# A change to a kernel

A Trainium2 kernel in raw Bass. Each change is traced through the code before it is run; then its result is given, and at the end why.

## The inputs

From the reference program:

~~~python
D_MODEL = 1024
BATCH = 1
SEQ = 256
DEPTH = 2
HEAD_DIM = 64
MOBA_HEADS = 8
SB_HEADS = 8
MOBA_WIDTH = MOBA_HEADS * HEAD_DIM
SB_WIDTH = SB_HEADS * HEAD_DIM
ATTN_IN = 3 * (MOBA_WIDTH + SB_WIDTH)
ATTN_OUT = MOBA_WIDTH + SB_WIDTH
MOBA_BLOCK = 256
MOBA_TOPK = 3
MOBA_Q_CHUNK = 32
SB_Q_BLOCK = 128
ROPE_THETA = 500000.0
ROPE_DIMS = HEAD_DIM // 4
GDN_HEADS = 8
GDN_HEAD_DIM = 128
GDN_WIDTH = GDN_HEADS * GDN_HEAD_DIM
GDN_IN = 4 * GDN_WIDTH + 2 * GDN_HEADS
GDN_CONV = 4
GDN_CHUNK = 64
FFN_HIDDEN = -(-8 * D_MODEL // (3 * 256)) * 256
N_EVEN = (DEPTH + 1) // 2
N_ODD = DEPTH // 2
EPS = 1e-6
CTX_LEN = 256
GRID_W = 64
D_FF = 2816
N_MOD = 9
D_MIX = 1024
F_GROUPS = 4
F_GROUP_DIM = 64
F_W = F_GROUPS * F_GROUP_DIM
CONV_HEADS = 4
CONV_HEAD_DIM = 64
CONV_W = CONV_HEADS * CONV_HEAD_DIM
CONV_K = 3
MLA_HEADS = 8
QK_NOPE = 64
QK_ROPE = 32
V_DIM = 64
Q_LORA = 384
KV_LORA = 256
MLA_OUT = MLA_HEADS * V_DIM
ROPE_BASE = 10000.0
AXIS_ROPE = QK_ROPE // 2
Q_BLOCK = 128
def setup_inputs(seed=0):
    out = dict(first_inputs(seed))
    for name, value in second_inputs(seed + 1).items():
        if name != "x":
            out[name + "_2"] = value
    return out
def setup_inputs(seed=0):
    import zlib
    import numpy as np
    out = dict(_drawn_inputs(seed))
    spreads = {}
    factors = {'norm_mix_g': 2.749,
     'gdn_norm_g': 4.95,
     'ctx_2': 3.817,
     'ffn1_norm_2': 8.0,
     'mix_norm_2': 5.676,
     'q_norm_2': 38.927,
     'kv_norm_2': 41.057,
     'ffn2_norm_2': 42.153,
     'final_norm_2': 8.129}
    for name, (base, spread) in spreads.items():
        noise = np.random.default_rng([zlib.crc32(name.encode()), seed]).standard_normal(out[name].shape)
        drawn = base * np.exp(spread * noise) if base else spread * noise
        out[name] = jnp.asarray(drawn.astype(out[name].dtype))
    for name, factor in factors.items():
        out[name] = (out[name] * factor).astype(out[name].dtype)
    return out
~~~

## The kernel

This version passes the check below. Parts that the changes do not touch are left out, as marked.

~~~python
from contextlib import ExitStack
import numpy as np
import concourse.bass as bass
from concourse import mybir
F32 = mybir.dt.float32
F32R = mybir.dt.float32r
I32 = mybir.dt.int32
ACT = mybir.ActivationFunctionType
ALU = mybir.AluOpType
AX_X = mybir.AxisListType.X
P = 128
D = 1024
KD = D // P
T = 256
# ... lines 15 to 18 left out
HEADS = 8
# ... lines 20 to 35 left out
W = T + 2
# ... lines 37 to 109 left out
    at, tables, start = {}, [], 0
# ... lines 111 to 128 left out
    at = vector_columns()
# ... lines 130 to 138 left out
    at = {}
# ... lines 140 to 146 left out
    def __init__(self, kind, weight, kt, n, tokens, row0=0, offsets=None, stride=BODY * P, loads=None, **more):
        self.kind, self.weight, self.kt, self.n, self.tokens = kind, weight, kt, n, tokens
# ... lines 149 to 164 left out
        for to, col, n in lin.pieces(j):
# ... lines 166 to 168 left out
    st = [("setup",), ("modulation", "first", 0, FIRST_UNITS)]
# ... lines 170 to 215 left out
WIDES = ((4, "attention", 6), (8, "attention", 7), (20, "delta", 7), (24, "delta", 7))
# ... lines 217 to 222 left out
    for unit0, count, first, last in HOSTS:
# ... lines 224 to 298 left out
def build(nc, dram, out, stages):
# ... lines 300 to 303 left out
    with ExitStack() as stack:
# ... lines 305 to 318 left out
        ada_raw = sb("ada_raw", [P, 2, D])
# ... lines 320 to 324 left out
        cond_rows = sb("cond_rows", [P, 2, D])
# ... lines 326 to 330 left out
        sq = sb("sq", [P, 2, 2 * T])
        rstd = sb("rstd", [P, 2 * T])
        tmp = sb("tmp", [P, 4, T])
# ... lines 334 to 336 left out
        def at(name, kib, shape, dt=F32):
            offset = (base + 63) // 64 * 64 + int(kib * 1024)
            size = int(np.prod(shape[1:])) * 4
            assert offset + size <= limit, (name, offset + size - limit)
            return nc.alloc_sbuf_tensor_at(name, shape, dt, offset=offset)
# ... lines 342 to 366 left out
        gates = at("gates", 35, [P, 8, 2, HEADS])
        z_conv = at("z_conv", 45.75, [P, 2, T])
        qk_first = at("qk_first", 50.125, [P, 6, 2 * T])
        qk_last = at("qk_last", 36, [P, 2, 2 * T])
        inv_l = at("inv_l", 37, [P, 2, 4, P])
        inv_m = at("inv_m", 41, [P, 2, 4, P])
        inv_x = at("inv_x", 45, [P, 2, 4, P])
        inv_y = at("inv_y", 49, [P, 2, 4, P])
# ... lines 375 to 385 stand in the diff
        r_in = at("r_in", 47, [P, 2, 2, P])
        state = at("state", 53, [P, 2, 2, P])
        o_sq = sq
        o_r = tmp
        proj2 = at("proj2", 0, [P, 14, 2 * T])
        lat_hi = at("lat_hi", 28, [P, 5, 2 * T], F32R)
# ... lines 392 to 402 left out
        ps = stack.enter_context(nc.psum_tensor("ps", [P, 8, 2 * T], F32))
# ... lines 404 to 409 left out
        def const(name, k=None):
            a, n = const_at[name]
            return consts[:, a:a + n] if k is None else consts[:, a + k * T:a + (k + 1) * T]
        ident, ones = const("ident"), const("ones")
# ... lines 414 to 427 left out
        s_evac = sem("tile_result_taken")
# ... lines 429 to 447 left out
        def event(name):
            if name not in done:
                done[name] = sem(name)
            return done[name]
# ... lines 452 to 456 left out
        def link(eng, ins, who):
            steps[who][1] += 1
            ins.then_inc(steps[who][0], 1)
            eng.wait_ge(*steps[who])
        def spread(a, n):
            return a.unsqueeze(1).to_broadcast([P, n, a.shape[-1]])
        def hidden_column(n):
            return 240 if n == T else 0
        def tiles_before(st):
            i = next(n for n, s in enumerate(stages) if s is st)
            return sum(s.n for s in stages[:i] if isinstance(s, Linear))
# ... lines 468 to 476 left out
        def scaled_place(feeds, c):
            to = feeds[1]
# ... lines 479 to 489 left out
        def wide_products(pe, n, k):
            i = KD * n + k
            bank = WIDES[n][2]
            pe.wait_ge(s_wide[i % 2], 16 * (i // 2 + 1))
            if k == 0 and any(w[2] == bank for w in WIDES[:n]):
                columns_before(pe, 4 + max(w[0] for w in WIDES[:n] if w[2] == bank))
            for j in range(4):
                last = nc.tensor.matmul(ps[32 * j:32 * j + 32, bank, :], cond_wide[:, k, :],
                                        wide_one[i % 2][:, HALF * j:HALF * (j + 1)], start=(k == 0), stop=(k == KD - 1))
            last.then_inc(event("modulation_rows_multiplied"), 1)
# ... lines 500 to 508 left out
        def wide_columns(dve, n):
            unit0, _, bank = WIDES[n]
# ... lines 511 to 524 left out
        def attention_tensor(pe, st):
            mm, tr = nc.tensor.matmul, nc.tensor.transpose
            wide_products(pe, 0, 0)
            pe.wait_ge(s_evac, tiles_before(st))
# ... lines 529 to 531 left out
            for n, j in enumerate((0, 4, 2, 6)):
                mm(ps[:, 2 + n, :], const("swap"), blk(j, 2), start=True, stop=True).then_inc(event("rotated"), 1)
# ... lines 534 to 541 left out
            def scores(u):
                r, q, k = rows_of(u)
                q, k = blk(q), blk(k)
                bank = ps[:, u % 2, :]
# ... lines 546 to 556 left out
            def middle(u):
                bank = ps[:, 2 + u % 2, :]
# ... lines 559 to 572 left out
            def values(u):
# ... lines 574 to 581 left out
                bank = ps[r, 4 + (u // 2) % 2, :]
# ... lines 583 to 607 left out
        def attention_scalar(act, st):
# ... lines 609 to 612 left out
            nc.scalar.activation(rstd[:, context], rstd[:, context], ACT.Exp, scale=-0.5).then_inc(event("context_rstd"), 1)
# ... lines 614 to 628 left out
            def out_weights(u):
# ... lines 630 to 632 left out
                else:
                    act.wait_ge(event("log_weights"), u - 7)
                    nc.scalar.activation(pt[:, u % 2], scn[:, u % 2], ACT.Exp).then_inc(event("weights_out"), 1)
# ... lines 636 to 650 left out
        def attention_vector(dve, st):
            V = nc.vector
            def roped(n):
                j = ROPE_ORDER[n]
                bank = 2 + (0, 2, 1, 3)[j // 2]
                dve.wait_ge(event("rotated"), bank - 1)
# ... lines 657 to 661 left out
            def front(u):
# ... lines 663 to 667 left out
                s, bank = sc[:, u % 3], ps[:, u % 2, 0:3 * P]
# ... lines 669 to 673 left out
                else:
                    V.tensor_scalar(s, bank, SCALE, None, ALU.mult).then_inc(event("scores_scaled"), 1)
            def probabilities(u):
# ... lines 677 to 682 left out
                else:
                    link(dve, V.scalar_tensor_tensor(out=p, in0=s, scalar=0.0, in1=p, op0=ALU.max, op1=ALU.add), "dve")
                    V.tensor_tensor(p, p, const("valid"), ALU.mult).then_inc(event("probs"), 1)
            def log_weights(u):
                dve.wait_ge(event("middle"), u + 1)
                dve.wait_ge(event("sb_masked"), u - 7)
                V.tensor_tensor(scn[:, u % 2], scn[:, u % 2], ps[:, 2 + u % 2, 0:3 * P], ALU.subtract).then_inc(event("log_weights"), 1)
# ... lines 690 to 692 left out
            for i in range(19):
# ... lines 694 to 702 left out
                if i >= 4 and i % 2 == 0:
                    b = (i - 4) // 2
                    dve.wait_ge(event("att_hi"), b + 1)
                    V.tensor_tensor(h_one[0][1][:, b, 0:T], ps[:, 4 + b % 2, 0:T], h_one[0][0][:, b, 0:T].bitcast(F32), ALU.subtract).then_inc(s_h, 1)
# ... lines 707 to 709 left out
        def attention_gpsimd(pool, st):
# ... lines 711 to 714 left out
            for u in range(8, 16):
                pool.wait_ge(event("scores_scaled"), u + 1)
                if u >= 10:
                    pool.wait_ge(event("weights_out"), u - 1)
                nc.gpsimd.tensor_tensor(scn[:, u % 2], sc[:, u % 3], const("invalid"), ALU.add).then_inc(event("sb_masked"), 1)
        def head_t(kind, h, c=None):
            b = blk(8 * kind + h)
# ... lines 722 to 750 stand in the diff
                pe.wait_ge(event("merge_bx_copied"), n + 1)
                if level > 1:
                    pe.wait_ge(event("inverse_turned_copied"), (G * 5 + level - 2) * 2 + s + 1)
                for m in range(4):
                    if level < 6:
                        last = mm(ps[:, 2 + s, m * P:(m + 1) * P], inv_y[:, s, m], inv_t[:, s, m], start=True, stop=True)
                    else:
                        last = mm(ps[:, 4 + s, m * P:(m + 1) * P], inv_t[:, s, m], inv_y[:, s, m], start=True, stop=True)
                last.then_inc(event("merge_xbx"), 1)
            def turn_inverse(G, level, s):
                for m in range(4):
                    last = tr(ps[:, 4 + s, m * P:(m + 1) * P], inv_x[:, s, m], ident)
                last.then_inc(event("inverse_turned"), 1)
            def turn(gr, s):
                pe.wait_ge(event("merged"), 14 * (gr // 2) + 14)
                for m in range(4):
                    tr(ps[:, 4 * s, m * P:(m + 1) * P], head_t(2, 2 * gr + m // 2, m % 2), ident)
                for i in range(2):
                    last = tr(ps[:, 4 * s + 1, i * P:(i + 1) * P], head_t(1, 2 * gr + i, 0), ident)
                last.then_inc(event("kv_turned"), 1)
# ... lines 771 to 777 stand in the diff
                for i in range(2):
                    last = mm(ps[:, 4 * s + 2, i * P:(i + 1) * P], kn[:, s, i], v_new[:, s, 2 * i], start=True, stop=True)
                last.then_inc(event("state_made"), 1)
            def keys_by_state(gr, s):
                pe.wait_ge(event("state_copied"), gr + 1)
                for i in range(2):
                    last = mm(ps[:, 4 * s + 2, i * P:(i + 1) * P], head_t(1, 2 * gr + i, 1), state[:, s, i], start=True, stop=True)
                last.then_inc(event("k_state"), 1)
            def second_values(gr, s):
                pe.wait_ge(event("second_rhs"), gr + 1)
                for i in range(2):
                    last = mm(ps[:, 4 * s + 2, T + i * P:T + (i + 1) * P], inv_y[:, s, 2 * i + 1], r_in[:, s, i], start=True, stop=True)
                last.then_inc(event("second_values"), 1)
            def outputs(gr, s):
                pe.wait_ge(event("second_values_copied"), gr + 1)
                for i in range(2):
                    o = ps[:, 4 * s, i * T:(i + 1) * T]
                    mm(o[:, 0:P], v_new[:, s, 2 * i], att_t[:, s, 2 * i], start=True, stop=True)
                    mm(o[:, P:T], v_new[:, s, 2 * i + 1], att_t[:, s, 2 * i + 1], start=True, stop=False)
                    last = mm(o[:, P:T], state[:, s, i], q_g[:, s, i], start=False, stop=True)
                last.then_inc(event("delta_out"), 1)
            def output_sums(gr, s):
                pe.wait_ge(event("delta_squared"), gr + 1)
                mm(ps[:, 4 * s + 1, :], ones, o_sq[:, s], start=True, stop=True).then_inc(event("delta_sums"), 1)
            for G in range(2):
# ... lines 803 to 825 stand in the diff
        def delta_step_tensor(pe, lin, t):
            mm = nc.tensor.matmul
            if lin.kind == "delta_in" and t >= 5 and t % 2 and t < 20:
                j = (t - 5) // 2
                pe.wait_ge(event("qk_squared"), j + 1)
                if j >= 2:
                    pe.wait_ge(event("qk_sums_taken"), j - 1)
                mm(ps[:, 4 + j % 2, :], ones, sq[:, j % 2], start=True, stop=True).then_inc(event("qk_sums"), 1)
            if lin.kind == "delta_in" and t == 1:
                pe.wait_ge(event("gate_blocks"), 1)
                for k in range(NT):
                    last = nc.tensor.transpose(ps[:, 6, k * P:(k + 1) * P], proj[:, 32 * T + k * P:32 * T + (k + 1) * P], ident)
                last.then_inc(event("ab_turned"), 1)
            if lin.kind == "delta_gate" and t == 2:
# ... lines 840 to 842 left out
                mm(ps[:, 6, T + 16:T + 32], ones, g, start=True, stop=True).then_inc(event("g_summed"), 1)
        def delta_squares(pool, lin):
            for j in range(8):
# ... lines 846 to 848 left out
                nc.gpsimd.tensor_tensor(sq[:, j % 2], blk(2 * j, 2), blk(2 * j, 2), ALU.mult).then_inc(event("qk_squared"), 1)
        def delta_step_scalar(act, lin, t):
# ... lines 851 to 860 left out
            if t == 0:
# ... lines 862 to 864 left out
                A(gates[:, 2], gates[:, 2], ACT.Exp, scale=-1.0).then_inc(event("gate_powers"), 1)
                A(gates[:, 3], gates[:, 1], ACT.Exp, scale=-1.0).then_inc(event("beta_powers"), 1)
                A(gates[:, 4, 0], heads_c[:, 0], ACT.Exp)
            if t == 1:
                act.wait_ge(event("gate_powers"), 1)
                A(gates[:, 2], gates[:, 2], ACT.Ln, bias=1.0).then_inc(event("gate_logs"), 1)
            for j in order[slice(*{1: (0, 3), 2: (3, 6), 3: (6, 8)}.get(t, (0, 0)))]:
                act.wait_ge(event("qk_sums_taken"), j + 1)
                A(qk_r(j), qk_r(j), ACT.Ln, bias=const("eps")).then_inc(event("qk_logs"), 1)
            if t == 4:
                act.wait_ge(event("g_cumulated"), 1)
                A(gates[:, 2], gates[:, 1], ACT.Exp)
                A(gates[:, 4], gates[:, 0], ACT.Exp).then_inc(event("gate_exps"), 1)
            for i in range(*{4: (0, 2), 5: (2, 4), 6: (4, 6), 7: (6, 8)}.get(t, (0, 0))):
                act.wait_ge(event("qk_logs"), i + 1)
                A(qk_r(order[i]), qk_r(order[i]), ACT.Exp, scale=-0.5).then_inc(event("qk_rstd"), 1)
        def qk_normed(dve, i):
            j = (0, 4, 1, 5, 2, 6, 3, 7)[i]
            dve.wait_ge(event("qk_rstd"), i + 1)
            nc.vector.scalar_tensor_tensor(out=blk(2 * j, 2), in0=blk(2 * j, 2), scalar=GD ** -0.5 if j < 4 else 1.0, in1=qk_r(j),
                                           op0=ALU.mult, op1=ALU.mult).then_inc(event("qk_normed"), 1)
        def delta_step_vector(dve, lin, t):
            V = nc.vector
            if lin.kind == "delta_in" and t == 2:
                dve.wait_ge(event("ab_turned"), 1)
                for k in range(NT):
                    V.tensor_tensor(gates[:, 0, k], ps[:, 6, k * P + P - 16:k * P + P - 8], heads_c[:, 1], ALU.add)
                    last = V.tensor_copy(gates[:, 1, k], ps[:, 6, k * P + P - 8:(k + 1) * P])
                last.then_inc(event("ab_copied"), 1)
            if lin.kind == "delta_gate" and t == 2:
                dve.wait_ge(event("gate_logs"), 1)
                dve.wait_ge(event("beta_powers"), 1)
                V.tensor_scalar(gates[:, 3], gates[:, 3], 1.0, None, ALU.add).then_inc(event("beta_sums"), 1)
                link(dve, V.scalar_tensor_tensor(out=gates[:, 5], in0=gates[:, 0], scalar=0.0, in1=gates[:, 2], op0=ALU.max, op1=ALU.add), "dve")
                for k in range(NT):
                    last = V.scalar_tensor_tensor(out=gates[:, 6, k], in0=gates[:, 5, k], scalar=-1.0, in1=gates[:, 4, 0], op0=ALU.mult, op1=ALU.mult)
                last.then_inc(event("g_ready"), 1)
                dve.wait_ge(event("beta_sums"), 1)
                V.reciprocal(gates[:, 3], gates[:, 3]).then_inc(event("beta_ready"), 1)
            if lin.kind == "delta_gate" and t == 3:
                flat = lambda n: gates[:, n].rearrange("p c h -> p (c h)")
# ... lines 906 to 911 stand in the diff
        def delta_scalar(act, st, split):
            A = nc.scalar.activation
            act.wait_ge(event("gate_blocks"), 9)
# ... lines 915 to 932 stand in the diff
                    if G == 0 and level < 5:
                        split(stages[stages.index(st) + 1], level - 1)
                groups = ((0, 2 * G), (1, 2 * G + 1))
                wide_copied(act, 2 + G)
                for s, gr in groups:
                    act.wait_ge(event("delta_out"), gr + 1)
                    A(o_sq[:, s], ps[:, 4 * s, :], ACT.Square).then_inc(event("delta_squared"), 1)
                for s, gr in groups:
                    act.wait_ge(event("delta_sums"), gr + 1)
                    last = A(rstd_of(s), ps[:, 4 * s + 1, :], ACT.Ln, scale=1.0 / GD, bias=const("eps"))
                link(act, last, "act")
                for s, gr in groups:
                    A(rstd_of(s), rstd_of(s), ACT.Exp, scale=-0.5).then_inc(event("delta_rstd"), 1)
                for s, gr in groups:
                    act.wait_ge(event("delta_gated"), gr + 1)
# ... lines 948 to 985 stand in the diff
                v, bank = (inv_x, 2 + s) if level < 6 else (inv_y, 4 + s)
# ... lines 987 to 1004 stand in the diff
            def second_rhs(gr, s):
                dve.wait_ge(event("k_state"), gr + 1)
                for i in range(2):
                    h = 2 * gr + i
                    last = V.scalar_tensor_tensor(out=r_in[:, s, i], in0=ps[:, 4 * s + 2, i * P:(i + 1) * P], scalar=gates[:, 5, 1, h:h + 1],
                                                  in1=vn[:, s, 2 * i + 1], op0=ALU.mult, op1=ALU.add)
                link(dve, last, "dve")
                for i in range(2):
                    h = 2 * gr + i
                    last = V.tensor_scalar(r_in[:, s, i], r_in[:, s, i], gates[:, 3, 1, h:h + 1], None, ALU.mult)
                last.then_inc(event("second_rhs"), 1)
            def second_copied(gr, s):
                dve.wait_ge(event("second_values"), gr + 1)
                V.tensor_copy(new_values(s)[:, :, 1], ps[:, 4 * s + 2, T:2 * T].rearrange("p (m n) -> p m n", m=2)).then_inc(event("second_values_copied"), 1)
            def gated(gr, s):
# ... lines 1020 to 1022 left out
                link(dve, V.scalar_tensor_tensor(out=o_sq[:, s], in0=ps[:, 4 * s, :], scalar=g, in1=rstd_of(s), op0=ALU.mult, op1=ALU.mult), "dve")
                V.tensor_tensor(o_sq[:, s], o_sq[:, s], blk(24 + 2 * gr, 2), ALU.mult).then_inc(event("delta_gated"), 1)
            def gated_lo(gr, s):
                dve.wait_ge(event("delta_hi"), gr + 1)
                V.tensor_tensor(h_one[0][1][:, 2 * gr:2 * gr + 2, 0:T], o_sq[:, s].rearrange("p (b n) -> p b n", b=2),
                                h_one[0][0][:, 2 * gr:2 * gr + 2, 0:T].bitcast(F32), ALU.subtract).then_inc(s_h, 2)
# ... lines 1029 to 1060 stand in the diff
            return 0 if st[1] == 0 else 1
        def mixer_block(lin, j):
            return MIXER_STEPS[lin.weight[1]]["order"][lin.more["first"] + j]
        def mixer_step_tensor(pe, lin, t):
            mm = nc.tensor.matmul
            layer = lin.weight[1]
            at_, n_s, g0 = MIXER_STEPS[layer], 2 - layer, lin.g0 - lin.more["first"]
            if t == at_["q_sums"]:
                pe.wait_ge(event("latents_added"), 3 * layer + 2)
                mm(ps[:, 7, 0:n_s * T], ones, ssq[:, 0:n_s * T], start=True, stop=True).then_inc(event("latent_sums"), 1)
            if t == at_["kv_sums"]:
                pe.wait_ge(event("latents_added"), 3 * layer + 3)
                mm(ps[:, 6, :], ones, rstd[:], start=True, stop=True).then_inc(event("latent_sums"), 1)
            if t in at_["features"]:
# ... lines 1075 to 1078 left out
                pe.wait_ge(s_evac, g0 + at_["f"] + f + 1)
# ... lines 1080 to 1085 left out
            if t == at_["turn"]:
                pe.wait_ge(s_evac, g0 + at_["kr"] + 1)
                pe.wait_ge(event("latent_rstd"), 2 * layer + 1)
                mm(ps[:, 7, 0:T], const("swap2"), proj2[:, 13, 0:T], start=True, stop=True).then_inc(event("k_rotated"), 1)
# ... lines 1090 to 1111 left out
        def mixer_step_scalar(act, lin, t):
# ... lines 1113 to 1116 left out
            if t in latent_squares(layer):
                e = latent_squares(layer).index(t)
                n = n_s * T if e < 3 else 2 * T
                act.wait_ge(s_evac, g0 + t + 1)
                if e >= 2:
                    act.wait_ge(event("latents_added"), 3 * layer + (2 if e == 4 else 1))
                nc.scalar.activation(sq[:, e % 2, 0:n], proj2[:, at_["order"][t], 0:n], ACT.Square).then_inc(event("latents_squared"), 1)
# ... lines 1124 to 1130 left out
            for n, width, r, bank, count in sums:
                nc.scalar.activation(r[:, 0:n], r[:, 0:n], ACT.Exp, scale=-0.5).then_inc(event("latent_rstd"), 1)
# ... lines 1133 to 1138 left out
        def latent_hi(act, layer, k):
# ... lines 1140 to 1142 left out
            nc.scalar.copy(lat_hi[:, dst, cols(c)], tmp[:, n % 4]).then_inc(event("latent_hi"), 1)
        def mixer_scalar(act, st):
            layer, n_s = st[1], 2 - st[1]
            hi = mixed_rows(st)[0]
            act.wait_ge(s_tile, tiles_before(st))
# ... lines 1148 to 1165 left out
        def latent_lo(dve, layer, k):
# ... lines 1167 to 1169 left out
            nc.vector.tensor_tensor(lat_lo[:, dst, cols(c)], tmp[:, n % 4], lat_hi[:, dst, cols(c)].bitcast(F32), ALU.subtract).then_inc(event("lat_written"), 1)
# ... lines 1171 to 1185 left out
        def mixer_step_vector(dve, lin, t):
# ... lines 1187 to 1190 left out
            if t == 2:
                dve.wait_ge(event("latents_squared"), 5 * layer + 2)
                V.tensor_tensor(ssq[:, 0:n], sq[:, 0, 0:n], sq[:, 1, 0:n], ALU.add).then_inc(event("latents_added"), 1)
            if t == 3:
                dve.wait_ge(event("latents_squared"), 5 * layer + 3)
                dve.wait_ge(event("latents_added"), 3 * layer + 1)
                V.tensor_tensor(ssq[:, 0:n], ssq[:, 0:n], sq[:, 0, 0:n], ALU.add).then_inc(event("latents_added"), 1)
            if t == at_["kv"] + 2:
                dve.wait_ge(event("latents_squared"), 5 * layer + 5)
                V.tensor_tensor(rstd[:], sq[:, 0, :], sq[:, 1, :], ALU.add).then_inc(event("latents_added"), 1)
# ... lines 1201 to 1211 left out
            if t == 10:
                dve.wait_ge(s_evac, g0 + t)
                convolved_rows(dve, layer, 0)
            if t == 11:
                dve.wait_ge(s_evac, g0 + t)
                conv_gated(layer, 0)
            if t == 13:
                dve.wait_ge(s_evac, g0 + t)
                convolved_rows(dve, layer, 1)
        def mixer_vector(dve, st):
# ... lines 1222 to 1224 left out
            dve.wait_ge(s_evac, tiles_before(st))
# ... lines 1226 to 1241 left out
        def rotate_query(pe, lin, h):
            L = lin.weight[1]
            pe.wait_ge(s_evac, lin.g0 + h + 1)
# ... lines 1245 to 1248 left out
            nc.tensor.matmul(ps[:, 6 + h % 2, 0:T], const("swap2")[0:MLA_QK], qh[0:MLA_QK, h, 0:T], start=True, stop=True).then_inc(event("q_rotated"), 1)
        def turn_values(pe, lin, h):
            L = lin.weight[1]
            pe.wait_ge(s_evac, lin.g0 + h + 1)
# ... lines 1253 to 1272 left out
        def mla_scores(pe, st, i):
            units, b0, L = mla_units(st), mla_base(st), mixer_base(st)
            h, q0, k0, nk = units[i]
            if i < 2:
                pe.wait_ge(event("q_roped"), 8 * L + 8)
                pe.wait_ge(s_evac, tiles_before(st) - 2 + 2 * i)
# ... lines 1279 to 1289 left out
        def mla_tensor(pe, st, tile):
            mm, tr = nc.tensor.matmul, nc.tensor.transpose
# ... lines 1292 to 1337 left out
        def mla_scalar(act, st):
# ... lines 1339 to 1348 left out
            act.wait_ge(s_tile, tiles_before(st))
# ... lines 1350 to 1371 left out
        def mla_vector(dve, st, split):
# ... lines 1373 to 1383 left out
            for i in range(n + 2):
# ... lines 1385 to 1394 left out
                if i >= 3 and i % 2:
# ... lines 1396 to 1398 left out
                    V.tensor_tensor(mixed_rows(st)[1][d], ps[:, 6 + b % 2, 0:T], mixed_rows(st)[0][d].bitcast(F32), ALU.subtract).then_inc(s_h, 1)
        block = stack.enter_context(nc.Block())
        @block.sync
        def _(sp):
# ... lines 1403 to 1410 left out
            def load_small():
                sp.dma_start(pos_i[:], dram["positions"].to_broadcast([P, T])).then_inc(s_pos, 16)
                sp.dma_start(heads_c[:, 0, :], dram["gdn_a_log"].to_broadcast([P, HEADS])).then_inc(s_rest, 16)
                sp.dma_start(heads_c[:, 1, :], dram["gdn_dt_bias"].to_broadcast([P, HEADS])).then_inc(s_rest, 16)
            def load(lin, j):
# ... lines 1416 to 1426 left out
                if g == COND_FIRST:
                    sp.dma_start(cond_rows[:, 0], dram["c"].to_broadcast([P, D])).then_inc(event("condition_rows_loaded"), 16)
                if g == second_from:
# ... lines 1430 to 1432 left out
                    sp.dma_start(cond_rows[:, 0], dram["c_2"].to_broadcast([P, D])).then_inc(event("condition_rows_loaded"), 16)
                    sp.dma_start(cond_rows[:, 1], dram["c_ctx_2"].unsqueeze(0).to_broadcast([P, D])).then_inc(event("condition_rows_loaded"), 16)
# ... lines 1435 to 1437 left out
            def unit_pair(unit, k):
# ... lines 1439 to 1442 left out
                sp.dma_start(ada_raw[:, k % 2], dram[name + "_by_feature"][layer][col + k * P:col + (k + 1) * P]).then_inc(s_ada_in[k % 2], 16)
# ... lines 1444 to 1488 left out
        def _(pe):
            mm, tr = nc.tensor.matmul, nc.tensor.transpose
            def tile(lin, j, h_waits, part=None):
# ... lines 1492 to 1500 left out
                if g >= RING:
                    pe.wait_ge(s_evac, g - RING + 1)
# ... lines 1503 to 1510 left out
                for k in part:
                    if h_waits is not None:
# ... lines 1513 to 1518 left out
            def early_tiles(lin, norm):
# ... lines 1520 to 1523 left out
                for k in range(KD):
                    pe.wait_ge(event("early_rows"), at_["early"] + k + 1)
                    for j in range(EARLY):
                        g = lin.g0 + j
                        slot = g % RING
                        if k == 0:
                            pe.wait_ge(s_lo, g + 1)
                            pe.wait_ge(s_evac, g - RING + 1)
                        for c in parts:
                            to = ps[:, 4 + j if c else slot, 0:W]
# ... lines 1534 to 1542 left out
            def stream_products(lin, j, c, rows):
                g = lin.g0 + j
                slot = g % RING
                if rows[0] == 0 and c == 1:
                    pe.wait_ge(s_lo, g + 1)
                    pe.wait_ge(s_evac, g - RING + 1)
# ... lines 1549 to 1900 left out
        def _(dve):
# ... lines 1902 to 1954 left out
            def epilogue(lin, j):
                g, slot = split_slot(lin, j)
                n = lin.tokens
                bank = ps[:, slot, 0:n]
# ... lines 1959 to 2089 left out
            def shift_columns(lin):
                which, to, n = lin.more["feeds"]
# ... lines 2092 to 2099 left out
            def scaled_lo(lin, j):
                _, to, n = lin.more["feeds"]
# ... lines 2102 to 2295 left out
    for i, lin in enumerate(matrices):
        lin.tiles = f"tiles_{i}"
# ... lines 2298 to 2307 left out
~~~

## The check

Each version is built for the chip and then run in the instruction-level simulator with its race detector on. The run must end, and the outputs must be finite and agree with the reference within bounds. A version can fail by a data race, a semaphore race, a deadlock, NaN or inf, wrong values, a read of memory that it has not written, or a refusal by the build. The simulator fills memory that was never written with NaN and refuses most reads of bytes that still belong to an earlier tile.

## Change 1, to the kernel above

~~~diff
--- before.py
+++ after.py
@@ -375,11 +375,8 @@
         inv_t = at("inv_t", 53, [P, 2, 4, P])
         att_t = at("att_t", 57, [P, 2, 4, P])
         q_g = at("q_g", 61, [P, 2, 2, P])
-        halves = lambda t: t[:].rearrange("p a n -> p (a n)").rearrange("p (a m n) -> p a m n", a=2, m=4)
-        d_a = [at("d_a", 41, [P, 4, P])[:], halves(sq)[:, 0]]
-        d_b = [at("d_b", 43, [P, 4, P])[:], halves(sq)[:, 1]]
-        d_c = [at("d_c", 53, [P, 4, P])[:], halves(tmp)[:, 0]]
-        d_e = [at("d_e", 55, [P, 4, P])[:], halves(tmp)[:, 1]]
+        d_a, d_b = ([t.rearrange("p (a m n) -> p a m n", a=2, m=4)[:, i] for t in (cond_rows[:, 0], ada_raw[:, 0])] for i in range(2))
+        d_c = [ada_raw[:, 1].rearrange("p (a m n) -> p a m n", a=2, m=4)[:, i] for i in range(2)]
         vn = at("vn", 37, [P, 2, 4, P])
         v_new = at("v_new", 41, [P, 2, 4, P])
         kn = at("kn", 45, [P, 2, 2, P])
@@ -722,29 +719,29 @@
             return b if c is None else b[:, c * P:(c + 1) * P]
         def delta_tensor(pe, st):
             mm, tr = nc.tensor.matmul, nc.tensor.transpose
-            pe.wait_ge(s_evac, tiles_before(st))
+            pe.wait_ge(s_evac, tiles_before(st) - 1)
             columns_before(pe, units_before(st))
-            pe.wait_ge(event("gate_exps"), 1)
-            def prepare(gr, s):
-                pe.wait_ge(event("gate_rows_in"), gr + 1)
+            def gate_sums(G, s):
+                pe.wait_ge(event("gate_rows_in"), 4 * G + s + 3)
+                mm(ps[:, 2 + s, :], ones, d_a[s].rearrange("p m n -> p (m n)"), start=True, stop=True).then_inc(event("group_products"), 1)
+            def beta_rows(G, s):
+                pe.wait_ge(event("gate_rows_in"), 4 * G + s + 1)
+                mm(ps[:, 6 + s, :], ones, d_b[s].rearrange("p m n -> p (m n)"), start=True, stop=True)
+            def products(G, s, kind, bank):
+                gr = 2 * G + s
                 pe.wait_ge(event("qk_normed"), 2 * gr + 2)
-                mm(ps[:, 4 * s, :], ones, d_a[s].rearrange("p m n -> p (m n)"), start=True, stop=True)
-                mm(ps[:, 4 * s + 1, :], ones, d_b[s].rearrange("p m n -> p (m n)"), start=True, stop=True)
                 for m in range(4):
                     h, c = 2 * gr + m // 2, m % 2
-                    mm(ps[:, 4 * s + 2, m * P:(m + 1) * P], head_t(1, h, c), head_t(1, h, c), start=True, stop=True)
-                    last = mm(ps[:, 4 * s + 3, m * P:(m + 1) * P], head_t(1, h, c), head_t(0, h, c), start=True, stop=True)
+                    last = mm(ps[:, bank + s, m * P:(m + 1) * P], head_t(1, h, c), head_t(kind, h, c), start=True, stop=True)
                 last.then_inc(event("group_products"), 1)
             def merge(G, level, s):
                 n = (G * 7 + level) * 2 + s
                 pe.wait_ge(event("merge_masked"), n + 1)
-                if level == 0:
-                    pe.wait_ge(event("group_prepared"), 2 * G + 2)
-                else:
+                if level:
                     pe.wait_ge(event("merged"), n - 1)
                 for m in range(4):
                     to = ps[:, s, m * P:(m + 1) * P]
-                    last = mm(to, inv_m[:, s, m], inv_x[:, s, m], start=True, stop=True) if level else tr(to, inv_m[:, s, m], ident)
+                    last = mm(to, inv_m[:, s, m], inv_x[:, s, m], start=True, stop=True) if level else tr(to, inv_t[:, s, m], ident)
                 last.then_inc(event("merge_bx"), 1)
             def merge2(G, level, s):
                 n = (G * 6 + level - 1) * 2 + s
@@ -771,7 +768,7 @@
             def first_values(gr, s):
                 pe.wait_ge(event("first_rhs"), gr + 1)
                 for i in range(2):
-                    last = mm(ps[:, 4 * s + 1, i * P:(i + 1) * P], inv_y[:, s, 2 * i], r_in[:, s, i], start=True, stop=True)
+                    last = mm(ps[:, 4 * s + 2, T + i * P:T + (i + 1) * P], inv_y[:, s, 2 * i], r_in[:, s, i], start=True, stop=True)
                 last.then_inc(event("first_values"), 1)
             def new_state(gr, s):
                 pe.wait_ge(event("first_values_copied"), gr + 1)
@@ -803,23 +800,33 @@
                 if G:
                     pe.wait_ge(s_h, st[1] + 4)
                     columns_before(pe, WIDES[2][0] + 4)
-                prepare(2 * G, 0)
-                prepare(2 * G + 1, 1)
+                for s in range(2):
+                    gate_sums(G, s)
+                for s in range(2):
+                    beta_rows(G, s)
+                    if not G and not s:
+                        pe.wait_ge(s_evac, tiles_before(st))
+                    products(G, s, 1, 0)
+                for s in range(2):
+                    products(G, s, 0, 4)
                 for level in range(7):
                     for s in range(2):
                         merge(G, level, s)
-                    for s in range(2):
                         if level > 1:
                             turn_inverse(G, level, s)
                     for s in range(2):
                         if level:
                             merge2(G, level, s)
-                    wide_products(pe, 2 + G, level)
-                wide_products(pe, 2 + G, 7)
-                for n, step in enumerate((turn, first_values, new_state, keys_by_state, second_values, outputs, output_sums)):
+                    if level < 6:
+                        wide_products(pe, 2 + G, level)
+                for step in (turn, first_values, new_state, keys_by_state, second_values, outputs, output_sums):
                     for s in range(2):
                         step(2 * G + s, s)
-                    if step is new_state:
+                    if step is turn:
+                        wide_products(pe, 2 + G, 6)
+                    if step is first_values:
+                        wide_products(pe, 2 + G, 7)
+                    if step is keys_by_state:
                         wide_turned(pe, 2 + G)
         def qk_r(j):
             return qk_first[:, j] if j < 6 else qk_last[:, j - 6]
@@ -906,6 +913,10 @@
                 dve.wait_ge(event("g_summed"), 1)
                 link(dve, V.tensor_copy(flat(0), ps[:, 6, T:T + 16]), "dve")
                 V.tensor_tensor(flat(1), ps[:, 6, T + 16:T + 32], flat(0), ALU.subtract).then_inc(event("g_cumulated"), 1)
+            if lin.kind == "delta_gate" and t in (3, 4):
+                dve.wait_ge(event("beta_ready"), 1)
+                for s in range(2):
+                    (beta_diagonals if t == 3 else gate_sums_in)(dve, 0, s)
             if lin.kind == "delta_gate" and 5 <= t < 8:
                 for i in range(2 * t - 10, 2 * t - 8):
                     qk_normed(dve, i)
@@ -915,18 +926,15 @@
             A(blk(24, 8), blk(24, 8), ACT.Silu).then_inc(event("z_gated"), 1)
             act.preload_act_table_set(LN_EXP)
             for G in range(2):
-                for s, gr in ((0, 2 * G), (1, 2 * G + 1)):
-                    act.wait_ge(event("decay_logs"), gr + 1)
-                    A(q_g[:, s], ps[:, 4 * s, :].rearrange("p (i c n) -> p i c n", i=2, c=2)[:, :, 1, :], ACT.Exp)
-                    A(d_e[s], d_c[s], ACT.Exp).then_inc(event("decays"), 1)
+                for s in range(2):
+                    act.wait_ge(event("decay_logs"), 2 * G + s + 1)
+                    A(d_c[s], d_c[s], ACT.Exp).then_inc(event("decays"), 1)
+                for s in range(2):
+                    A(q_g[:, s], ps[:, 2 + s, :].rearrange("p (i c n) -> p i c n", i=2, c=2)[:, :, 1, :], ACT.Exp).then_inc(event("decays"), 1)
                 for level in range(1, 7):
                     for s in range(2):
-                        n = (G * 7 + level) * 2 + s
-                        act.wait_ge(event("merge_bx"), n + 1)
-                        if level == 1 and s == 0:
-                            act.wait_ge(event("group_prepared"), 2 * G + 2)
+                        act.wait_ge(event("merge_bx"), (G * 7 + level) * 2 + s + 1)
                         nc.scalar.copy(inv_t[:, s], ps[:, s, :].rearrange("p (m n) -> p m n", m=4)).then_inc(event("merge_bx_copied"), 1)
-                    for s in range(2):
                         if level > 1:
                             act.wait_ge(event("inverse_turned"), (G * 5 + level - 2) * 2 + s + 1)
                             nc.scalar.copy(inv_y[:, s], ps[:, 4 + s, :].rearrange("p (m n) -> p m n", m=4)).then_inc(event("inverse_turned_copied"), 1)
@@ -948,38 +956,46 @@
                     nc.scalar.copy(h_one[0][0][:, 2 * gr:2 * gr + 2, 0:T], o_sq[:, s].rearrange("p (b n) -> p b n", b=2)).then_inc(event("delta_hi"), 1)
         def rstd_of(s):
             return o_r[:, 2 * s:2 * s + 2].rearrange("p a n -> p (a n)")
+        def spread_gates(n, G, s):
+            h = 4 * G + 2 * s
+            return gates[:, n].rearrange("p c h -> p h c")[:, h:h + 2].unsqueeze(3).to_broadcast([P, 2, 2, P])
+        def gate_sums_in(dve, G, s):
+            nc.vector.tensor_tensor(d_a[s].rearrange("p (i c) n -> p i c n", i=2), const("upto").unsqueeze(1).unsqueeze(1).to_broadcast([P, 2, 2, P]),
+                                    spread_gates(6, G, s), ALU.mult).then_inc(event("gate_rows_in"), 1)
+        def beta_diagonals(dve, G, s):
+            nc.vector.tensor_tensor(d_b[s].rearrange("p (i c) n -> p i c n", i=2), ident.unsqueeze(1).unsqueeze(1).to_broadcast([P, 2, 2, P]),
+                                    spread_gates(3, G, s), ALU.mult).then_inc(event("gate_rows_in"), 1)
         def delta_vector(dve, st, split):
             V = nc.vector
             dve.wait_ge(event("beta_ready"), 1)
             dve.wait_ge(event("gate_exps"), 1)
             link(dve, V.tensor_scalar(gates[:, 5], gates[:, 4], -1.0, None, ALU.mult), "dve")
-            def gate_rows(gr, s):
+            def decay_logs(G, s):
+                dve.wait_ge(event("group_products"), 6 * G + s + 1)
                 for m in range(4):
-                    h, c = 2 * gr + m // 2, m % 2
-                    V.tensor_scalar(d_a[s][:, m], const("upto"), gates[:, 6, c, h:h + 1], None, ALU.mult)
-                    last = V.tensor_scalar(d_b[s][:, m], ident, gates[:, 3, c, h:h + 1], None, ALU.mult)
-                last.then_inc(event("gate_rows_in"), 1)
-            def decay_logs(gr, s):
-                dve.wait_ge(event("group_products"), gr + 1)
-                for m in range(4):
-                    h, c = 2 * gr + m // 2, m % 2
-                    last = V.tensor_scalar(d_c[s][:, m], ps[:, 4 * s, m * P:(m + 1) * P], gates[:, 0, c, h:h + 1], 0.0, ALU.subtract, ALU.min)
+                    h, c = 4 * G + 2 * s + m // 2, m % 2
+                    last = V.tensor_scalar(d_c[s][:, m], ps[:, 2 + s, m * P:(m + 1) * P], gates[:, 0, c, h:h + 1], 0.0, ALU.subtract, ALU.min)
                 last.then_inc(event("decay_logs"), 1)
-            def prepared(gr, s):
-                dve.wait_ge(event("decays"), gr + 1)
-                bank = lambda n: ps[:, 4 * s + n, :].rearrange("p (m n) -> p m n", m=4)
-                link(dve, V.tensor_tensor(d_e[s], d_e[s], spread(const("upto"), 4), ALU.mult), "dve")
-                V.tensor_tensor(att_t[:, s], bank(3), d_e[s], ALU.mult)
-                link(dve, V.tensor_tensor(inv_l[:, s], bank(2), d_e[s], ALU.mult), "dve")
-                V.tensor_tensor(inv_l[:, s], bank(1), inv_l[:, s], ALU.mult)
+            def bank(n):
+                return ps[:, n, :].rearrange("p (m n) -> p m n", m=4)
+            def couplings(G, s):
+                dve.wait_ge(event("decays"), 4 * G + s + 1)
+                dve.wait_ge(event("group_products"), 6 * G + s + 3)
+                link(dve, V.tensor_tensor(inv_l[:, s], bank(s), d_c[s], ALU.mult), "dve")
+                V.tensor_tensor(inv_l[:, s], bank(6 + s), inv_l[:, s], ALU.mult).then_inc(event("group_prepared"), 1)
+            def query_couplings(G, s):
+                dve.wait_ge(event("group_products"), 6 * G + s + 5)
+                link(dve, V.tensor_tensor(d_c[s], d_c[s], spread(const("upto"), 4), ALU.mult), "dve")
+                V.tensor_tensor(att_t[:, s], bank(4 + s), d_c[s], ALU.mult)
+            def decayed_queries(G, s):
+                dve.wait_ge(event("decays"), 4 * G + s + 3)
                 for i in range(2):
-                    last = V.tensor_tensor(q_g[:, s, i], q_g[:, s, i], head_t(0, 2 * gr + i, 1), ALU.mult)
-                last.then_inc(event("group_prepared"), 1)
+                    V.tensor_tensor(q_g[:, s, i], q_g[:, s, i], head_t(0, 4 * G + 2 * s + i, 1), ALU.mult)
             def merged(G, level, s):
                 if level == 0:
                     dve.wait_ge(event("merge_bx"), G * 14 + s + 1)
                     V.tensor_tensor(inv_x[:, s], spread(ident, 4), ps[:, s, :].rearrange("p (m n) -> p m n", m=4), ALU.subtract)
-                    V.tensor_tensor(inv_y[:, s], spread(ident, 4), inv_m[:, s], ALU.subtract).then_inc(event("merged"), 1)
+                    V.tensor_tensor(inv_y[:, s], spread(ident, 4), inv_t[:, s], ALU.subtract).then_inc(event("merged"), 1)
                     return
                 n = (G * 6 + level - 1) * 2 + s
                 dve.wait_ge(event("merge_xbx"), n + 1)
@@ -987,18 +1003,23 @@
                 V.tensor_tensor(v[:, s], v[:, s], ps[:, bank, :].rearrange("p (m n) -> p m n", m=4), ALU.subtract).then_inc(event("merged"), 1)
             def first_rhs(gr, s):
                 dve.wait_ge(event("kv_turned"), gr + 1)
-                link(dve, V.tensor_copy(vn[:, s], ps[:, 4 * s, :].rearrange("p (m n) -> p m n", m=4)), "dve")
+                for i in range(2):
+                    h = 2 * gr + i
+                    last = V.tensor_scalar(r_in[:, s, i], ps[:, 4 * s, 2 * i * P:(2 * i + 1) * P], gates[:, 3, 0, h:h + 1], None, ALU.mult)
+                last.then_inc(event("first_rhs"), 1)
+            def kept_keys(gr, s):
                 for i in range(2):
                     h = 2 * gr + i
                     V.tensor_scalar(kn[:, s, i], ps[:, 4 * s + 1, i * P:(i + 1) * P], gates[:, 2, 0, h:h + 1], None, ALU.mult)
-                    last = V.tensor_scalar(r_in[:, s, i], vn[:, s, 2 * i], gates[:, 3, 0, h:h + 1], None, ALU.mult)
-                last.then_inc(event("first_rhs"), 1)
+            def kept_values(gr, s):
+                V.tensor_copy(vn[:, s].rearrange("p (i c) n -> p i c n", i=2)[:, :, 1],
+                              ps[:, 4 * s, :].rearrange("p (i c n) -> p i c n", i=2, c=2)[:, :, 1])
             two = lambda n: ps[:, n, 0:T].rearrange("p (m n) -> p m n", m=2)
             def new_values(s):
                 return v_new[:, s].rearrange("p (i c) n -> p i c n", i=2)
             def first_copied(gr, s):
                 dve.wait_ge(event("first_values"), gr + 1)
-                V.tensor_copy(new_values(s)[:, :, 0], two(4 * s + 1)).then_inc(event("first_values_copied"), 1)
+                V.tensor_copy(new_values(s)[:, :, 0], ps[:, 4 * s + 2, T:2 * T].rearrange("p (m n) -> p m n", m=2)).then_inc(event("first_values_copied"), 1)
             def state_copied(gr, s):
                 dve.wait_ge(event("state_made"), gr + 1)
                 V.tensor_copy(state[:, s], two(4 * s + 2)).then_inc(event("state_copied"), 1)
@@ -1029,32 +1050,50 @@
             for G in range(2):
                 if G:
                     dve.wait_ge(s_h, st[1] + 4)
-                for step in (gate_rows, decay_logs, prepared):
-                    for s in range(2):
-                        step(2 * G + s, s)
-                    if G == 0 and step is gate_rows:
-                        for i in range(6, 8):
-                            qk_normed(dve, i)
-                        dve.wait_ge(event("qk_normed"), 8)
+                for s in range(2):
+                    decay_logs(G, s)
+                if G == 0:
+                    for i in range(6, 8):
+                        qk_normed(dve, i)
+                    dve.wait_ge(event("qk_normed"), 8)
+                for s in range(2):
+                    couplings(G, s)
                 for level in range(7):
                     for s in range(2):
                         merged(G, level, s)
+                    if level == 0:
+                        for s in range(2):
+                            query_couplings(G, s)
+                    if level == 1:
+                        for s in range(2):
+                            decayed_queries(G, s)
                     if G == 0 and 2 <= level < 5:
                         split(stages[stages.index(st) + 1], level - 2)
-                for step in (first_rhs, first_copied, state_copied, second_rhs, second_copied, gated, gated_lo):
+                    if G == 0 and level >= 5:
+                        for s in range(2):
+                            (beta_diagonals if level == 5 else gate_sums_in)(dve, 1, s)
+                for s in range(2):
+                    first_rhs(2 * G + s, s)
+                for s in range(2):
+                    kept_keys(2 * G + s, s)
+                    first_copied(2 * G + s, s)
+                for s in range(2):
+                    kept_values(2 * G + s, s)
+                for step in (state_copied, second_rhs, second_copied, gated, gated_lo):
                     for s in range(2):
                         step(2 * G + s, s)
-                    if step is second_rhs:
+                    if step is second_copied:
                         wide_columns(dve, 2 + G)
         def delta_gpsimd(pool, st):
             for G in range(2):
                 for level in range(7):
                     for s in range(2):
                         n = (G * 7 + level) * 2 + s
-                        pool.wait_ge(event("group_prepared"), 2 * G + 2)
-                        if level:
-                            pool.wait_ge(event("merge_bx" if level > 1 else "merged"), n - 1)
-                        nc.gpsimd.tensor_tensor(inv_m[:, s], inv_l[:, s], spread(const(f"merge{level}"), 4), ALU.mult).then_inc(event("merge_masked"), 1)
+                        pool.wait_ge(event("group_prepared"), 2 * G + s + 1)
+                        if level > 1:
+                            pool.wait_ge(event("merge_bx"), n - 1)
+                        to = inv_m if level else inv_t
+                        nc.gpsimd.tensor_tensor(to[:, s], inv_l[:, s], spread(const(f"merge{level}"), 4), ALU.mult).then_inc(event("merge_masked"), 1)
         def mixed_rows(st):
             return h_one[0] if st[1] else (h_hi, h_lo)
         def mixer_base(st):
~~~

### Trace

1. Diff in order.
- Scratch: `d_a`, `d_b` move to halves of `cond_rows[:, 0]` and `ada_raw[:, 0]`, and `d_c` to `ada_raw[:, 1]`. `d_e` goes.
- PE: `prepare` splits into `gate_sums` (banks 2,3), `beta_rows` (6,7) and `products` (0,1, then 4,5). The entry wait becomes `tiles_before(st) - 1`. The `gate_exps` wait and the level-0 `group_prepared` wait go. Level 0 transposes `inv_t`.
- `first_values` moves to bank 4s+2, columns T to 2T. `wide_products` 6 and 7 and `wide_turned` move later.
- DVE: gate rows are made at steps 3 and 4 and at levels 5 and 6. Preparation is split, and so is `first_rhs`.
- ACT: Exp works in place on `d_c`, and copies are interleaved per s.
- Pool: level 0 writes `inv_t`, and one wait goes.

2. Shapes. 1024 floats = 2·4·128, so each half is [P,4,P]. The outer generator unpacks i = 0 and then 1, which makes `d_a` both first halves and `d_b` both second halves. `spread_gates` picks heads h, h+1 with c innermost, so m = 2i+c and h = 4G+2s+i, as before. Each operand has three free dims, which fits the three 3-D patterns the Trainium skill's DVE scalar-operand page names for this instruction.

3. `gate_rows_in`. Step 3 gives 1,2 (beta) and step 4 gives 3,4 (sums). Levels 5 and 6 of G=0 give 5,6 and 7,8. PE waits `4 * G + s + 3` = 3,4,7,8 and `4 * G + s + 1` = 1,2,5,6, which match. Is `gates[:, 6]` complete when read? The reciprocal signalling `beta_ready` follows its writes on the strict-FIFO Vector queue, and `dve.wait_ge(event("beta_ready"), 1)` precedes the reader.

4. `group_products` gains six per G: sums 1,2, key products 3,4, query products 5,6. The waits are `6 * G + s + 1`, `+3` and `+5`. Bank 6+s has no increment of its own, but `beta_rows(s)` precedes `products(s)` and matmuls complete in order. `decays` gains four: 1,2 for Exp and 3,4 for `q_g`, matching `4G+s+1` and `4G+s+3`.

5. Does the early PE entry hit a tile being drained? Banks 2, 3, 6 and 7 are written before `pe.wait_ge(s_evac, tiles_before(st))`, and banks 0,1 after it. The last tile must therefore sit in bank 0 or 1. The stages would come to 24+8+44+24 tiles and then 33, so the last index would be 132, and with a ring of four that is bank 0. RING and the stage list are left out, so this is support and not proof. Bank 6 held `g_summed`; the DVE reads it before making the diagonals, so `gate_rows_in` covers that. Banks 4,5 held the `qk_sums`: `qk_normed` needs `qk_rstd`, whose Exps follow all eight logs on ACT, and each log waits on `qk_sums_taken`.

6. Bank 7 is shared by `beta_rows(.,1)` and `wide_products`. The first wide product follows `merge(G,0,1)`, which waits `merge_masked`. Pool raises that only after `group_prepared >= 2G+2`, and the increment sits on the DVE op reading bank 7. In G=1 `columns_before(pe, WIDES[2][0] + 4)` stands before `beta_rows`.

7. Collision on banks 2,3? ACT's `q_g` reads come after both `decay_logs` waits, so the DVE has left them. The next PE write is `merge2` at level 1. It waits `merge_bx_copied`, issued by ACT after those reads.

8. Levels. At level 0 Pool writes `inv_t[s]`, PE transposes it and the DVE reads it for `inv_y`. ACT overwrites it after `merge_bx` level 1, whose PE side waited `merged >= 14G+1+s`, exactly that DVE op. Pool's level 1 writes `inv_m` without `merged`, but nothing at level 0 now reads `inv_m`. At level 2 it waits `merge_bx >= 14G+3+s`, level 1's reader. Level 6 follows the same formula.

9. Query couplings read bank 4+s. `turn_inverse` first writes it at level 2, after `merge` waited `merged >= 14G+3+s`. Query couplings precede level 1's `merged` on the DVE, so they are finished. The interleaved ACT order (copy, turned copy, per s) matches PE's merge, turn, merge, turn, so no cycle forms.

10. SBUF overlaps. `qk_first` ends at 62.125 KiB and `q_g` spans 61–63. Only block j=5 overlaps, and it was consumed as i=3 before `delta_vector`. The pending i=6,7 read 56.125–58.125 and 38–40, clear of ACT's write. `inv_l`, `att_t` and Pool's `inv_t` come after `qk_normed >= 8`. In G=1 `inv_t` covers `state`; group preparation needs PE products issued after `outputs`.

11. Tail. `first_rhs` reads m = 2i, the same chunk 0. `first_values` no longer overwrites the turned keys in bank 4s+1, which `kept_keys` still reads. `kn` is written before `first_values_copied`, awaited by `new_state`. `kept_values` precedes `state_copied`; `second_rhs` waits `k_state`, which follows `state_copied`, so `vn` is settled. Bank 4s is reused only after `second_values_copied`. Bank 4s+2 is used by halves, each half written again only behind the copy of what it held.

12. `wide_products` runs k=0..5 in the levels, 6 after `turn` and 7 after `first_values`, eight in all. ACT's `wide_copied` needs nothing later than these, and `wide_turned` follows them. The DVE reaches `wide_columns` after `second_copied`, which PE can serve.

13. Unmasked decay. `inv_l` no longer receives `upto`; `min` with 0 keeps the values finite. It is right only if every `merge{level}` mask selects one triangle. The mask builder is left out.

14. Scratch ownership. `cond_rows[:, 0]` is reloaded with `c_2` at `second_from`, and `ada_raw` receives unit DMAs. The loading order and guards are left out and unchanged, and no printed line places such a load or a needed read inside delta. A conflict would be a race or a wrong modulation, but none is shown.

15. Weighing. Every printed count, bank handover and alias closes. The riskiest new access is the scratch in `ada_raw` and `cond_rows`, for which no printed line conflicts or fully closes the matter. Among the new accesses that do close, the riskiest is `beta_rows` in bank 7, closed by `pool.wait_ge(event("group_prepared"), 2 * G + s + 1)`. The forecast is a pass. If it fails, a race on the borrowed buffers would be met first, then wrong values from a symmetric mask.

Verdict before the run: it passes the check (chance of passing: 70 in 100).

### Result

The version passed the check. It also gave the right result on a Trainium2 chip.

## Why change 1 passed

A near version read memory that it had not written, or went out of bounds:

~~~text
RuntimeError: Attempt to read data for sbuf tensor qk_first_76 (id: 53) accessed memory that's potentially conflicting with
  - inv_t_82 (line 341, 
~~~

From that version to this one (the hunks that bear on the fault; 5 others are left out):

~~~diff
--- before.py
+++ after.py
@@ -1053,7 +1052,9 @@
                     dve.wait_ge(s_h, st[1] + 4)
                 for s in range(2):
-                    if G == 0:
-                        beta_diagonals(dve, G, s)
                     decay_logs(G, s)
+                if G == 0:
+                    for i in range(6, 8):
+                        qk_normed(dve, i)
+                    dve.wait_ge(event("qk_normed"), 8)
                 for s in range(2):
                     couplings(G, s)
@@ -1067,13 +1068,9 @@
                         for s in range(2):
                             decayed_queries(G, s)
-                    if G == 0 and level == 2:
-                        for i in range(6, 8):
-                            qk_normed(dve, i)
-                        dve.wait_ge(event("qk_normed"), 8)
                     if G == 0 and 2 <= level < 5:
                         split(stages[stages.index(st) + 1], level - 2)
                     if G == 0 and level >= 5:
                         for s in range(2):
-                            (gate_sums_in if level == 5 else beta_diagonals)(dve, 1, s)
+                            (beta_diagonals if level == 5 else gate_sums_in)(dve, 1, s)
                 for s in range(2):
                     first_rhs(2 * G + s, s)
~~~

The easiest place to break is the last pair of `qk_normed` calls. Index 6 gives j=3, so it reads `qk_first[:, 3]` at 56.125–58.125 KiB. `inv_t` spans 53–57, and its s=1 half spans 55–57. Index 7 reads `qk_last[:, 1]` at 38–40, inside `inv_l` at 37–41.

This version runs both calls and `dve.wait_ge(event("qk_normed"), 8)` before `couplings`. Pool writes `inv_t` at level 0 only after `pool.wait_ge(event("group_prepared"), 2 * G + s + 1)`, which `couplings` raises. So the old rows are consumed first.

The near version made these calls at `G == 0 and level == 2`. By then Pool had written `inv_t` at level 0, and ACT had a level-1 copy into it. The message names exactly this pair: a read of `qk_first` against `inv_t`. That the read is index 6 is recounted from the addresses.

The deciding rule comes from the message and the code: the simulator refuses most reads, under the old name, of bytes that an aliasing tensor has written, until they are written under the old name again. The kernel before the change had the same protection, with the pair before `prepared`.

The trace in hindsight. The forecast was right. Step 10 decided it: the pending reads at "56.125–58.125 and 38–40" and the writes of `inv_l`, `att_t` and `inv_t` after `qk_normed >= 8` all recount correctly. Step 5 is false in one detail: only banks 2, 3 and 6 are written before `pe.wait_ge(s_evac, tiles_before(st))`. That wait stands after `beta_rows` of s=0, so `beta_rows` of s=1 writes bank 7 after it, and so do the query products in banks 4 and 5. The slip makes the early entry look wider than it is and does not change the forecast. Step 15 ranked the borrowed scratch as riskiest and did not single out this order, though step 10 had closed it. Step 5 rested on a guessed RING and stage list, step 13 on the unseen mask builder, and step 14 on unseen load guards. The pass settles them for this build and these inputs, and the correct chip result agrees.

To carry over. When a change delays the last read of a tensor whose SBUF addresses are shared, compute the byte range of each pending block. Find the semaphore chain that holds every aliasing write, on all engines, behind that read.
